# A change to a kernel

A Trainium2 kernel in raw Bass. Each change is traced through the code before it is run; then its result is given, and at the end why.

## The inputs

From the reference program:

~~~python
D_MODEL = 1024
BATCH = 1
SEQ = 1024
DEPTH = 1
D_MIX = D_MODEL
ATTN_WIDTH = D_MIX // 2
CONV_WIDTH = D_MIX - ATTN_WIDTH
DV = 128
N_ATTN_HEADS = ATTN_WIDTH // DV
DK = DV // 2
ROT_DIM = DK // 4
ROPE_THETA = 500000.0
Q_COLS = N_ATTN_HEADS * 2 * DK
K_COLS = N_ATTN_HEADS * 2 * DK
V_COLS = N_ATTN_HEADS * DV
IN_COLS = Q_COLS + K_COLS + V_COLS + 3 * CONV_WIDTH
CONV_K = 3
Q_BLOCK = 128
NORM_EPS = 1e-6
N_GROUPS = 4
EXPERTS_PER_GROUP = 8
N_EXPERTS = N_GROUPS * EXPERTS_PER_GROUP
TOP_K = 2
D_FF_EXPERT = D_MODEL // 2
MOE_BLOCK = 256
kernel_name = "hymba_diffattn_shortconv_hiermoe"
_drawn_inputs = setup_inputs
def setup_inputs(seed: int = 0) -> dict:
    key = jax.random.key(seed)
    ks = jax.random.split(key, 24)
    f32 = jnp.float32
    def nrm(k, shape, scale):
        return jax.random.normal(k, shape, f32) * scale
    def gain(k, shape):
        return 1.0 + 0.02 * jax.random.normal(k, shape, f32)
    x = jax.random.normal(ks[0], (BATCH, SEQ, D_MODEL), f32)
    offsets = jax.random.randint(ks[1], (BATCH, 1), 0, 1024, dtype=jnp.int32)
    positions = (offsets + jnp.arange(SEQ, dtype=jnp.int32)[None, :]).astype(jnp.int32)
    return {
        "x": x,
        "positions": positions,
        "attn_norm_gain": gain(ks[2], (DEPTH, D_MODEL)),
        "w_in": nrm(ks[3], (DEPTH, D_MODEL, IN_COLS), D_MODEL ** -0.5),
        "q_norm_gain": gain(ks[4], (DEPTH, DK)),
        "k_norm_gain": gain(ks[5], (DEPTH, DK)),
        "lambda_q1": nrm(ks[6], (DEPTH, DK), 0.1),
        "lambda_k1": nrm(ks[7], (DEPTH, DK), 0.1),
        "lambda_q2": nrm(ks[8], (DEPTH, DK), 0.1),
        "lambda_k2": nrm(ks[9], (DEPTH, DK), 0.1),
        "subln_gain": gain(ks[10], (DEPTH, DV)),
        "conv_w": nrm(ks[11], (DEPTH, CONV_K, CONV_WIDTH), CONV_K ** -0.5),
        "conv_out_gain": gain(ks[12], (DEPTH, CONV_WIDTH)),
        "w_out": nrm(ks[13], (DEPTH, D_MIX, D_MODEL), D_MIX ** -0.5),
        "ffn_norm_gain": gain(ks[14], (DEPTH, D_MODEL)),
        "w_group_router": nrm(ks[15], (DEPTH, D_MODEL, N_GROUPS), D_MODEL ** -0.5),
        "w_expert_router": nrm(ks[16], (DEPTH, N_GROUPS, D_MODEL, EXPERTS_PER_GROUP), D_MODEL ** -0.5),
        "w_gate": nrm(ks[17], (DEPTH, N_EXPERTS, D_MODEL, D_FF_EXPERT), D_MODEL ** -0.5),
        "w_up": nrm(ks[18], (DEPTH, N_EXPERTS, D_MODEL, D_FF_EXPERT), D_MODEL ** -0.5),
        "w_down": nrm(ks[19], (DEPTH, N_EXPERTS, D_FF_EXPERT, D_MODEL), D_FF_EXPERT ** -0.5),
    }
def setup_inputs(seed=0):
    import zlib
    import numpy as np
    out = dict(_drawn_inputs(seed))
    spreads = {}
    factors = {'q_norm_gain': 3.172,
     'k_norm_gain': 3.496,
     'lambda_q1': 2.882,
     'lambda_k2': 6.07,
     'subln_gain': 11.991,
     'conv_out_gain': 10.747,
     'ffn_norm_gain': 6.108}
    for name, (base, spread) in spreads.items():
        noise = np.random.default_rng([zlib.crc32(name.encode()), seed]).standard_normal(out[name].shape)
        drawn = base * np.exp(spread * noise) if base else spread * noise
        out[name] = __import__('jax').numpy.asarray(drawn.astype(out[name].dtype))
    for name, factor in factors.items():
        out[name] = (out[name] * factor).astype(out[name].dtype)
    return out
~~~

## The kernel

This version passes the check below. Parts that the changes do not touch are left out, as marked.

~~~python
from contextlib import ExitStack
import concourse.bass as bass
from concourse import mybir
F32 = mybir.dt.float32
F32R = mybir.dt.float32r
BF16 = mybir.dt.bfloat16
U32 = mybir.dt.uint32
I32 = mybir.dt.int32
ALU = mybir.AluOpType
ACT = mybir.ActivationFunctionType
AX = mybir.AxisListType
P = 128
T = 1024
D = 1024
NT = T // P
KC = D // P
HEADS = 4
DV = 128
DK = 64
UNITS = 24
UNIT_AFTER = (4, 5, 6, 6, 7, 7, 9, 11, 13, 14, 15, 15, 17, 19, 21, 22, 23, 23, 24, 25, 26, 28, 31, 31)
TILES = (3, 7, 6, 5, 4, 2, 1, 0)
FIRST = 5
EARLY = ((), (0,), (1,), (2,), (3, 4), (5,), (6,), ())
CONV = 512
CT = CONV // P
ROT = 16
THETA = 500000.0
EPS = 1e-6
GROUPS = 4
PER_GROUP = 8
E = GROUPS * PER_GROUP
FF = 512
FC = FF // P
TOP_K = 2
COL_Q, COL_K, COL_V, COL_B, COL_C, COL_U = 0, 512, 1024, 1536, 2048, 2560
LAMBDA_INIT = 0.2
MASKED = -1e30
SLOTS = 96
MORE = (T - 1) // SLOTS
SPARE = (T * TOP_K - E) // SLOTS
# ... lines 42 to 48 stand in the diff
    for e in range(E):
        order += [(e, q) for q in range(4)]
        order += [(e - 1, q) for q in (4, 5)] if e >= 1 else []
    return order + [(E - 1, q) for q in (4, 5)]
ORDER = tile_order()
PLACE = {tile: i for i, tile in enumerate(ORDER)}
class Shared:
    pass
class Order:
    def __init__(self, eng, sem):
        self.eng, self.sem, self.n, self.start, self.i, self.steps = eng, sem, 0, 0, None, 0
    def value(self, n):
        return self.start + n if self.i is None else self.i * self.steps + (self.start + n)
    def mark(self, ins):
        ins.then_inc(self.sem, 1)
        self.n += 1
        return self.n
    def wait(self, n):
        self.eng.wait_ge(self.sem, self.value(n))
    def then(self, ins):
        self.wait(self.mark(ins))
    def enter(self, i, steps):
        self.start, self.n, self.i, self.steps = self.start + self.n, 0, i, steps
    def leave(self, times):
        assert self.n == self.steps, (self.n, self.steps)
        self.start, self.n, self.i = self.start + times * self.steps, 0, None
def layer_kernel(nc, x, positions, attn_norm_gain, w_in, q_norm_gain, k_norm_gain, lambda_q1,
                 lambda_k1, lambda_q2, lambda_k2, subln_gain, conv_w, conv_out_gain, w_out,
                 ffn_norm_gain, w_group_router, w_expert_router, w_gate, w_up, w_down, out):
    ctx = ExitStack()
    with ctx:
# ... lines 80 to 83 left out
        def at(name, kb, shape, dtype=F32):
            return nc.alloc_sbuf_tensor_at(name, shape, dtype, offset=base + int(kb * KB))
        ps = ctx.enter_context(nc.psum_tensor("banks", [P, 8, 512], F32))
        def sem(name):
            return ctx.enter_context(nc.semaphore(name))
        xn2_rows = nc.dram_tensor("xn2_rows", [T, D], F32, kind="Internal").ap()
        out_rows = out.rearrange("b t d -> (b t) d")
        x_rows = x.rearrange("b t d -> (b t) d")
        ident = at("ident", 0, [P, P])
# ... lines 93 to 107 left out
        pos_i = at("pos_i", 4.03125, [P, NT], I32)
# ... lines 109 to 124 left out
        x_stage = [at(f"x_stage{t}", 76 + 8 * (NT - 1 - t), [P, D]) for t in range(NT)]
        xn = [at(f"xn{b}", 72 + 8 * b, [P, D]) for b in range(2)]
        gain1_c = at("gain1_c", 3.8125, [P, KC])
        squares = at("squares", 96, [P, D])
# ... lines 129 to 143 left out
        wo_hi = [at(f"wo_hi{n}", 40 - 32 * n, [P, CT, D], F32R) for n in range(2)]
        wo_lo = [at(f"wo_lo{n}", 56 - 32 * n, [P, CT, D], F32R) for n in range(2)]
        wo_raw = [at(f"wo_raw{n}", 56 - 32 * n, [P, CT, D]) for n in range(2)]
        probs = [at(f"probs{b}", 152 + 4 * b, [P, T]) for b in range(2)]
        probs1 = at("probs_m1", 160, [P, T])
        q_dup = [at(f"q_dup{b}", 1.5 + b, [P, 2, 2, DK]) for b in range(2)]
        mapsT = at("mapsT", 164, [P, NT, P])
        qt_hi = [at(f"qt_hi{b}", 168 + b, [P, 2, P], F32R) for b in range(2)]
        qt_lo = [at(f"qt_lo{b}", 170 + b, [P, 2, P], F32R) for b in range(2)]
        ma_hi = [at(f"ma_hi{b}", 172 + 2 * b, [P, HEADS, P], F32R) for b in range(2)]
        ma_lo = [at(f"ma_lo{b}", 180 + 2 * b, [P, HEADS, P], F32R) for b in range(2)]
        mc_hi = at("mc_hi", 176, [P, CT, P], F32R)
        mc_lo = at("mc_lo", 178, [P, CT, P], F32R)
        h_sb = [at(f"h_sb{b}", 184 + 4 * b, [P, D]) for b in range(2)]
        hn = at("hn", 192, [P, KC, P])
        hnT = at("hnT", 196, [P, KC, P])
        gain2 = at("gain2", 200, [P, D])
        w_route = at("w_route", 204, [P, KC, GROUPS + E])
        logits = at("logits", 205.25, [P, 2, GROUPS + E])
        in_slot = [at(f"in_slot{k}", 153 + 4 * k, [P, NT, SLOTS]) for k in range(TOP_K)]
        entry = [at(f"entry{k}", 161 + 4 * k, [P, NT, 2, E]) for k in range(TOP_K)]
        places_a = at("places_a", 153, [P, TOP_K, FIRST, E])
        chosen_a = at("chosen_a", 157, [P, FIRST, E], BF16)
        o_sb = [at(f"o_sb{b}", 6.5 + 0.5 * b, [P, DV]) for b in range(2)]
        o_sq = at("o_sq", 5, [P, DV])
        qk_ss = at("qk_ss", 206.53125, [P, 2, 4])
        qk_rstd = at("qk_rstd", 206.5625, [P, 2, 4])
        neg_max = at("neg_max", 206.59375, [P, 2, 2])
        sums = at("sums", 206.625, [P, 4, 2])
        inv_sums = at("inv_sums", 206.6875, [P, 4, 2])
        ratio = at("ratio", 206.75, [P, 2])
        o_ss = at("o_ss", 206.78125, [P, 2])
# ... lines 176 to 200 stand in the diff
        place_1 = place(at, kept, "place_1", [P, TOP_K, E])
        place_2 = at("place_2", 5, [P, TOP_K, 2, E])
        iota_f = place(at, kept, "iota_f", [P, E])
        key = place(at, kept, "key", [P, E])
        el = place(at, kept, "el", [P, E])
        cnt = place(at, kept, "cnt", [P, E])
        sum_a = place(at, kept, "sum_a", [P, E], BF16)
        weight = place(at, kept, "weight", [P, TOP_K, NT])
        slot = place(at, kept, "slot", [P, TOP_K, NT])
        tok = place(at, kept, "tok", [P, NT])
        group_max = place(at, kept, "group_max", [P, 1])
        low = place(at, kept, "low", [P, 1])
        top = place(at, kept, "top", [P, TOP_K])
        shifted_g = place(at, kept, "shifted_g", [P, GROUPS])
        outside = place(at, kept, "outside", [P, GROUPS])
        gate_sum = place(at, kept, "gate_sum", [P, NT])
        ratio_2 = place(at, kept, "ratio_2", [P, NT])
        gate_all = place(at, kept, "gate_all", [P, NT])
        gain2_c = place(at, kept, "gain2_c", [P, KC])
        iota_b = at("iota_b", 1.5, [P, SPARE])
        full = at("full", 1.625, [P, MORE])
        table_parts = sem("table_parts")
        table_summed = sem("table_summed")
        loaded = [sem(f"loaded{r}") for r in range(RING)]
        hi_ready = sem("hi_ready")
        lo_ready = sem("lo_ready")
        used = sem("used")
        def load_part(eng, e, q, buffer, done):
            if q < 4:
                rows_of = (w_gate, w_up)[q % 2][0, bass.ds(e, 1)].rearrange("a (p c) n -> p (a c) n", c=KC)
                eng.dma_start(buffer[:].rearrange("p (c n) -> p c n", c=4),
                              rows_of[:, 4 * (q // 2):4 * (q // 2) + 4, :]).then_inc(done, 16)
            else:
                rows_of = w_down[0, bass.ds(e, 1)].rearrange("a (p c) n -> p (a c) n", c=FC)
                eng.dma_start(buffer[:].rearrange("p (c n) -> p c n", c=2),
                              rows_of[:, 2 * (q - 4):2 * (q - 4) + 2, :]).then_inc(done, 16)
        def load_tile(eng, i):
            e, q = ORDER[i]
            load_part(eng, e, q, raw[i % RING], loaded[i % RING])
        def landed(i):
            return 16 * (i // RING + 1)
        s = Shared()
        s.ps, s.ident, s.ident_b, s.causal_b, s.before_b, s.ones_b = ps, ident, ident_b, causal_b, before_b, ones_b
        s.x_rows, s.positions, s.attn_norm_gain, s.w_in = x_rows, positions, attn_norm_gain, w_in
        s.q_norm_gain, s.k_norm_gain, s.subln_gain = q_norm_gain, k_norm_gain, subln_gain
        s.lambdas = (lambda_q1, lambda_k1, lambda_q2, lambda_k2)
        s.conv_w, s.conv_out_gain, s.w_out, s.ffn_norm_gain = conv_w, conv_out_gain, w_out, ffn_norm_gain
        s.w_group_router, s.w_expert_router, s.out_rows, s.xn2_rows = w_group_router, w_expert_router, out_rows, xn2_rows
        s.cos2, s.sin2, s.qk_gain, s.conv_taps, s.sub_gain = cos2, sin2, qk_gain, conv_taps, sub_gain
# ... lines 250 to 265 left out
        s.at, s.in_slot, s.entry, s.places_a, s.chosen_a = at, in_slot, entry, places_a, chosen_a
        s.hot, s.place_1, s.iota_f, s.key, s.el, s.sum_a = hot, place_1, iota_f, key, el, sum_a
        s.place_2 = place_2
        s.iota_r, s.tok, s.weight, s.slot = iota_r, tok, weight, slot
        s.group_max, s.low, s.top, s.shifted_g, s.outside = group_max, low, top, shifted_g, outside
        s.gate_sum, s.ratio_2, s.gate_all, s.gain2_c = gate_sum, ratio_2, gate_all, gain2_c
        s.cnt, s.iota_b, s.full, s.rows = cnt, iota_b, full, rows
        s.hi_ready, s.w_lo, s.raw, s.w_hi, s.lo_ready = hi_ready, w_lo, raw, w_hi, lo_ready
        s.loaded, s.table_parts, s.table_summed, s.table_i = loaded, table_parts, table_summed, table_i
        s.table_w = table_w
        s.spare_n, s.spare_e, s.idx_spare = spare_n, spare_e, idx_spare
        s.w_spare, s.y_sb, s.hidT_hi, s.rT_hi, s.silu = w_spare, y_sb, hidT_hi, rT_hi, silu
        s.hidT_lo, s.rT_lo, s.hid, s.spare_xT = hidT_lo, rT_lo, hid, spare_xT
# ... lines 279 to 282 left out
def front(nc, sem, s, later, spare):
    ps = s.ps
    ident, ident_b, causal_b = s.ident, s.ident_b, s.causal_b
# ... lines 286 to 369 left out
    counted = sem("counted")
# ... lines 371 to 373 left out
    dve_own = sem("dve_own")
# ... lines 375 to 446 left out
    def routed_at(i):
        return ps[:, 5 if i < NT - 2 else 4, 128:128 + GROUPS + E]
# ... lines 449 to 461 left out
    with nc.Block() as block:
        @block.sync
        def _(sp):
# ... lines 465 to 521 left out
            with nc.allow_non_contiguous_dma(reason="the routers' narrow weights"):
                sp.dma_start(s.gain2_c[:], s.ffn_norm_gain[0].rearrange("(c p) -> p c", p=P)).then_inc(route_in, 16)
                sp.dma_start(s.w_route[:, :, 0:GROUPS], s.w_group_router[0].rearrange("(c p) g -> p c g", p=P)).then_inc(route_in, 16)
                for g in range(GROUPS):
                    sp.dma_start(s.w_route[:, :, GROUPS + g * PER_GROUP:GROUPS + (g + 1) * PER_GROUP],
                                 s.w_expert_router[0, g].rearrange("(c p) e -> p c e", p=P)).then_inc(route_in, 16)
            sp.wait_ge(conv_mean, 2)
            sp.dma_start(s.gain2[:], s.ffn_norm_gain[0:1, :].to_broadcast([P, D])).then_inc(gain2_in, 16)
# ... lines 530 to 552 left out
            for i in range(CONV_KEYS[1] + 1, RING):
# ... lines 554 to 560 left out
        def _(pool):
            own = Order(pool, pool_own)
            def rstd_x(t):
                pool.wait_ge(x_squared, t + 1)
                own.then(pool.tensor_scalar(s.ss_x[:, t:t + 1], s.ss_x[:, t:t + 1], 1.0 / D, EPS, ALU.mult, ALU.add))
# ... lines 566 to 622 left out
            own.mark(pool.memset(ident[:], 0.0))
            own.then(pool.memset(s.neg_half[:], -0.5))
            pool.affine_select(out=ident[:], in_=ident[:], compare_op=ALU.not_equal, fill=1.0, base=0,
# ... lines 626 to 655 left out
            def route_constants():
# ... lines 657 to 661 left out
                pool.wait_ge(route_in, 16 * (2 + GROUPS))
                pool.tensor_tensor(s.w_route[:], s.w_route[:], s.gain2_c[:].unsqueeze(2).to_broadcast([P, KC, GROUPS + E]),
# ... lines 664 to 686 left out
            for e in range(2):
                pool.indirect_dma_start(
                    out=s.rows[e][:].rearrange("p c q -> p (c q)"), out_offset=None, in_=s.xn2_rows,
                    in_offset=bass.IndirectOffsetOnAxis(ap=s.table_i[:, e:e + 1], axis=0),
                    bounds_check=last_row, oob_is_err=False).then_inc(s.rows_in[e], 16)
            iota(s.iota_b[:], [[1, SPARE]], 0).then_inc(route_consts, 1)
# ... lines 693 to 698 left out
        def _(act):
# ... lines 700 to 789 left out
            def square_h(i):
# ... lines 791 to 794 left out
                act.activation(s.hn[:].rearrange("p c q -> p (c q)"), s.h_sb[b][:], ACT.Square, scale=D ** -0.5,
                               accum_out=s.h_ss[:, b:b + 1]).then_inc(h_squared, 1)
            def square_last_h(n):
# ... lines 798 to 803 left out
                act.activation(s.hn[:].rearrange("p c q -> p (c q)")[:, half_cols(n)], s.h_sb[b][:, half_cols(n)], ACT.Square,
                               scale=D ** -0.5, accum_out=s.h_ss[:, c:c + 1]).then_inc(h_squared, 1)
# ... lines 806 to 821 left out
            def exponent_gates(i):
                act.wait_ge(shifted, 2 * i + 1)
                act.activation(s.shifted_g[:], s.shifted_g[:], ACT.Exp, accum_out=s.gate_sum[:, i:i + 1]).then_inc(gate_exp, 1)
            def exponent_top(i):
                act.wait_ge(shifted, 2 * i + 2)
                act.activation(s.ratio_2[:, i:i + 1], s.ratio_2[:, i:i + 1], ACT.Exp).then_inc(gate_exp, 1)
# ... lines 828 to 831 left out
            def split_hi(i):
                act.wait_ge(s.loaded[i], s.landed(i))
                act.copy(s.w_hi[i][:], s.raw[i][:]).then_inc(s.hi_ready, 1)
# ... lines 835 to 948 left out
        def _(dve):
# ... lines 950 to 1089 left out
            low, top, key, el = s.low[:], s.top, s.key, s.el
            def choose_group(i):
                gates = s.logits[:, i % 2, 0:GROUPS]
# ... lines 1093 to 1097 left out
                do(dve.tensor_reduce(s.group_max[:], gates, axis=AX.X, op=ALU.max))
                dve.tensor_tensor(s.shifted_g[:], gates, s.group_max[:].to_broadcast([P, GROUPS]), sub).then_inc(shifted, 1)
                do(dve.scalar_tensor_tensor(key[:, 0:GROUPS], gates, s.group_max[:], s.iota_f[:, 0:GROUPS], lt, add))
                do(dve.tensor_reduce(low, key[:, 0:GROUPS], axis=AX.X, op=ALU.min))
                do(dve.tensor_tensor(s.outside[:], key[:, 0:GROUPS], low.to_broadcast([P, GROUPS]), gt))
                by_group = lambda a: a.rearrange("p (g e) -> p g e", g=GROUPS)
                do(dve.scalar_tensor_tensor(by_group(el[:]), s.outside[:].unsqueeze(2).to_broadcast([P, GROUPS, PER_GROUP]), MASKED,
                                            by_group(s.logits[:, i % 2, GROUPS:]), mul, add))
            def choose_first(i):
                do(dve.tensor_reduce(top[:, 0:1], el[:], axis=AX.X, op=ALU.max))
                do(dve.scalar_tensor_tensor(key[:], el[:], top[:, 0:1], s.iota_f[:], lt, add))
                do(dve.tensor_reduce(low, key[:], axis=AX.X, op=ALU.min))
                do(dve.tensor_tensor(s.hot[:, 0, i, :], key[:], low.to_broadcast([P, E]), eq))
            def choose_second(i):
                do(dve.scalar_tensor_tensor(el[:], s.hot[:, 0, i, :], 2 * MASKED, el[:], mul, add))
                do(dve.tensor_reduce(top[:, 1:2], el[:], axis=AX.X, op=ALU.max))
                dve.tensor_tensor(s.ratio_2[:, i:i + 1], top[:, 1:2], top[:, 0:1], sub).then_inc(shifted, 1)
                do(dve.scalar_tensor_tensor(key[:], el[:], top[:, 1:2], s.iota_f[:], lt, add))
                do(dve.tensor_reduce(low, key[:], axis=AX.X, op=ALU.min))
                dve.tensor_tensor(s.hot[:, 1, i, :], key[:], low.to_broadcast([P, E]), eq).then_inc(chosen, 1)
            def weigh_tokens(i, i1=None):
                c = slice(i, i1 or i + 1)
                dve.wait_ge(gate_exp, 2 * (i1 or i + 1))
                do(dve.scalar_tensor_tensor(s.gate_all[:, c], s.ratio_2[:, c], 1.0, s.gate_sum[:, c], add, mul))
                do(dve.reciprocal(s.weight[:, 0, c], s.gate_all[:, c]))
                do(dve.tensor_tensor(s.weight[:, 1, c], s.weight[:, 0, c], s.ratio_2[:, c], mul))
            def fill_entries(i0, i1):
                n = i1 - i0
                for k in range(TOP_K):
# ... lines 1127 to 1129 left out
            def sum_first():
                dve.wait_ge(chosen, FIRST)
                do(dve.tensor_tensor(s.chosen_a[:], s.hot[:, 0, 0:FIRST, :], s.hot[:, 1, 0:FIRST, :], add))
                do(dve.reduce_sum(key[:], s.chosen_a[:].rearrange("p t e -> p e t"), axis=AX.X))
                dve.tensor_copy(s.sum_a[:], key[:]).then_inc(summed_a, 1)
            def place_first():
                dve.wait_ge(counted, 1)
                for k in range(TOP_K):
# ... lines 1138 to 1140 left out
            def slots_first():
                for k in range(TOP_K):
                    own.mark(dve.tensor_tensor(s.in_slot[k][:, 0:FIRST, :], s.slot[:, k, 0:FIRST].unsqueeze(2).to_broadcast([P, FIRST, SLOTS]),
                                               s.iota_r[:].unsqueeze(1).to_broadcast([P, FIRST, SLOTS]), eq))
            def place_tile(i):
                dve.wait_ge(counted, i - FIRST + 2)
                do(dve.tensor_tensor(s.place_1[:], s.hot[:, :, i, :], count_cols(i).unsqueeze(1).to_broadcast([P, TOP_K, E]), mul))
                do(dve.reduce_sum(s.slot[:, :, i:i + 1], s.place_1[:].unsqueeze(2), axis=AX.X))
                for k in range(TOP_K):
                    own.mark(dve.tensor_tensor(s.in_slot[k][:, i, :], s.iota_r[:], s.slot[:, k, i:i + 1].to_broadcast([P, SLOTS]), eq))
            def place_last():
# ... lines 1152 to 1154 left out
                do(dve.tensor_tensor(s.place_2[:], s.hot[:, :, i0:NT, :], cols.unsqueeze(1).to_broadcast([P, TOP_K, n, E]), mul))
                do(dve.reduce_sum(s.slot[:, :, i0:NT], s.place_2[:], axis=AX.X))
                for k in range(TOP_K):
# ... lines 1158 to 1189 left out
            def split_lo(i):
                dve.wait_ge(s.hi_ready, i + 1)
                dve.tensor_tensor(s.w_lo[i % RING][:], s.raw[i % RING][:], s.w_hi[i % HI][:].bitcast(F32),
# ... lines 1193 to 1334 left out
            do(dve.tensor_scalar(s.table_i[:, 0:E], ps[0:SLOTS, 3, 0:E], float(NO_TOKEN), None, add))
            dve.sem_inc(table_ready, 1)
            do(dve.tensor_copy(s.table_w[:, 0:E], ps[0:SLOTS, 3, E:2 * E]))
# ... lines 1338 to 1345 left out
        def _(pe):
            def turn_x(t):
# ... lines 1348 to 1351 left out
                for c in range(KC):
                    ins = pe.transpose(ps[:, a + c // 4, (c % 4) * P:(c % 4 + 1) * P], s.xn[t % 2][:, c * P:(c + 1) * P], ident[:])
                ins.then_inc(xn_turned, 1)
            def turn_first_x():
                a, _ = x_banks(0)
                for n in range(2):
                    pe.wait_ge(xn_ready, n + 1)
                    for c in range(4 * n, 4 * n + 4):
                        ins = pe.transpose(ps[:, a + n, c % 4 * P:(c % 4 + 1) * P], s.xn[0][:, c * P:(c + 1) * P], ident[:])
# ... lines 1361 to 1377 left out
            def multiply_unit(n, chunks=range(KC)):
# ... lines 1379 to 1384 left out
                o, w_hi, w_lo = ps[:, 2 + n % 2, :], s.c_hi[j % 2], s.c_lo[j % 2]
                for c in chunks:
# ... lines 1387 to 1389 left out
                    ins = pe.matmul(o, w_lo[:, c, :], s.xT_hi[half][:, c, :], start=False, stop=(c == KC - 1))
                if KC - 1 in chunks:
                    ins.then_inc(unit_done, 1)
            def turn_k(p):
# ... lines 1394 to 1398 left out
                for m in range(2):
                    ins = pe.transpose(ps[:, 6 + p % 2, m * P:(m + 1) * P], s.k_tm[p % 2][:, m, :, :].rearrange("p e d -> p (e d)"), ident[:])
# ... lines 1401 to 1413 left out
            def turn_q(g):
# ... lines 1415 to 1420 left out
                for m in range(2):
                    ins = pe.transpose(ps[:, 5, 256 + m * P:256 + (m + 1) * P], s.q_dup[g % 2][:, m, :, :].rearrange("p e d -> p (e d)"), ident[:])
# ... lines 1423 to 1448 left out
            def turn_maps(g, part):
# ... lines 1450 to 1460 left out
                for j in range(4 * part, min(t + 1, 4 * part + 4)):
                    ins = pe.transpose(ps[:, 4, (j % 4) * P:(j % 4 + 1) * P], s.probs[g % 2][:, j * P:(j + 1) * P], ident[:])
                ins.then_inc(mapsB_turned if part else mapsA_turned, 1)
            def turn_o(g):
# ... lines 1465 to 1472 left out
                pe.transpose(o_turned_at(g), s.o_sb[g % 2][:], ident[:]).then_inc(o_turned, 1)
# ... lines 1474 to 1516 left out
            def turn_h(i, part):
# ... lines 1518 to 1526 left out
                for c in range(4):
                    ins = pe.transpose(ps[:, h_bank(i, part), c * P:(c + 1) * P], s.h_sb[i % 2][:, (4 * part + c) * P:(4 * part + c + 1) * P], ident[:])
# ... lines 1529 to 1548 left out
            def count_tile(i):
# ... lines 1550 to 1552 left out
                for b in range(FIRST, i):
                    for k in range(TOP_K):
                        pe.matmul(o, s.ones_b[:], s.hot[:, k, b, :], start=False, stop=False)
                for k in range(TOP_K):
                    ins = pe.matmul(o, s.before_b[:], s.hot[:, k, i, :], start=False, stop=(k == TOP_K - 1))
                ins.then_inc(counted, 1)
            def count_all():
                pe.matmul(ps[:, 1, CNT], s.ones_b[:], s.sum_a[:], start=True, stop=False)
                for b in range(FIRST, NT):
                    for k in range(TOP_K):
                        ins = pe.matmul(ps[:, 1, CNT], s.ones_b[:], s.hot[:, k, b, :], start=False, stop=(b == NT - 1 and k == TOP_K - 1))
                ins.then_inc(counted, 1)
            def sum_table(i0, i1):
                for i in range(i0, i1):
                    for k in range(TOP_K):
                        ins = pe.matmul(ps[0:SLOTS, 3, 0:2 * E], s.in_slot[k][:, i, :], s.entry[k][:, i, :, :].rearrange("p a b -> p (a b)"),
                                        start=(i == 0 and k == 0), stop=(i == NT - 1 and k == TOP_K - 1))
# ... lines 1570 to 1642 left out
            pe.wait_ge(counted, 1)
            count_tile(FIRST)
            route_tile(NT - 2, None)
            multiply_out(NT - 1, 2)
            multiply_out(NT - 1, 3)
            turn_h(NT - 1, 0)
            route_tile(NT - 1, None, (0,))
            turn_h(NT - 1, 1)
            route_tile(NT - 1, None, (1,))
            count_tile(NT - 2)
            pe.wait_ge(placed, 1)
            sum_table(0, FIRST + 1)
            count_tile(NT - 1)
            pe.wait_ge(placed, 2)
            sum_table(FIRST + 1, NT)
            count_all()
            pe.wait_ge(logits_copied, NT)
            pe.wait_ge(s.hi_ready, 2)
            for n in range(WARM):
                pe.matmul(ps[:, 2, :], s.w_hi[1][:, 0:P], s.w_hi[0][:, 0:512], start=True, stop=True)
            later.tensor(pe)
            spare.tensor(pe)
def place(at, rooms, name, shape, dtype=F32):
    n = 1
    for d in shape[1:]:
        n *= d
    size = -(-n * (2 if dtype == BF16 else 4) // 32) / 32
    room = [r for r in rooms if r[0] + size <= r[1]][0]
    room[0] += size
    return at(name, room[0] - size, shape, dtype)
def spare_rooms(s):
    small = [[1.75, 3.5], [6.5, 8.0], [201.0, 205.2]]
    large = [[8.0, 72.0]]
    x = Shared()
    x.ends = place(s.at, small, "ends", [P, E])
    x.extra = place(s.at, small, "extra", [P, E])
    x.over = place(s.at, small, "over", [P, E, MORE])
    x.ones_e = place(s.at, small, "ones_e", [P, E])
    x.starts = place(s.at, small, "starts", [P, E])
    x.spare_f = place(s.at, small, "spare_f", [P, SPARE])
    x.first = place(s.at, small, "first", [P, TOP_K * NT])
    x.nth = place(s.at, small, "nth", [P, TOP_K * NT])
    x.later = place(s.at, small, "later", [P, TOP_K * NT])
    x.table_f = place(s.at, small, "table_s", [SLOTS, 2, SPARE])
    x.in_block = place(s.at, large, "in_block", [P, TOP_K * NT, SPARE])
    x.entry = place(s.at, large, "entry_s", [P, TOP_K * NT, 2, SPARE])
    x.in_slot = place(s.at, large, "in_slot_s", [P, TOP_K * NT, SLOTS])
    x.passed = place(s.at, large, "passed", [P, SPARE, E])
    x.which = place(s.at, large, "which", [P, TOP_K * NT, E])
    x.beyond = place(s.at, large, "beyond", [P, TOP_K * NT, MORE])
    return x
def spare_count(dve, do, s, x):
    mul, add = ALU.mult, ALU.add
    row = lambda a, k, m: a.unsqueeze(1).to_broadcast([P, k, m])
    col = lambda a, k, m: a.unsqueeze(2).to_broadcast([P, k, m])
    do(dve.tensor_tensor(x.over[:], col(s.cnt[:], E, MORE), row(s.full[:], E, MORE), ALU.is_gt))
    do(dve.reduce_sum(x.extra[:], x.over[:], axis=AX.X))
    do(dve.memset(x.ones_e[:], 1.0))
    do(dve.tensor_tensor_scan(x.ends[:], x.ones_e[:], x.extra[:], 0.0, mul, add))
    do(dve.tensor_copy(s.spare_n[:], x.ends[:, E - 1:E]))
def spare_places(dve, do, s, x):
    mul, add, sub = ALU.mult, ALU.add, ALU.subtract
    row = lambda a, k, m: a.unsqueeze(1).to_broadcast([P, k, m])
    col = lambda a, k, m: a.unsqueeze(2).to_broadcast([P, k, m])
    do(dve.tensor_tensor(x.starts[:], x.ends[:], x.extra[:], sub))
    do(dve.tensor_tensor(x.passed[:], row(x.ends[:], SPARE, E), col(s.iota_b[:], SPARE, E), ALU.is_le))
    do(dve.reduce_sum(x.spare_f[:], x.passed[:], axis=AX.X))
    do(dve.tensor_scalar(s.spare_e[:], x.spare_f[:], E - 1.0, None, ALU.min))
def spare_choices(dve, do, s, x):
    n = TOP_K * NT
# ... lines 1713 to 1725 left out
def spare_parts(dve, do, s, x):
    n = TOP_K * NT
# ... lines 1728 to 1731 left out
    do(dve.tensor_tensor(x.in_block[:], col(x.first[:], n, SPARE), s.iota_b[:].unsqueeze(1).to_broadcast([P, n, SPARE]), eq))
    for k in range(TOP_K):
        part = slice(k * NT, (k + 1) * NT)
        do(dve.tensor_tensor(x.entry[:, part, 0, :], x.in_block[:, part, :], col(s.tok[:], NT, SPARE), mul))
    do(dve.tensor_tensor(x.entry[:, :, 1, :], x.in_block[:], col(flat(s.weight[:]), n, SPARE), mul))
def spare_columns(dve, do, s, x):
    do(dve.tensor_copy(x.table_f[:], s.ps[0:SLOTS, 3, 0:2 * SPARE].rearrange("p (a b) -> p a b", a=2)))
    do(dve.tensor_scalar(s.table_i[:, E:], x.table_f[:, 0, :], float(NO_TOKEN), None, ALU.add))
    do(dve.tensor_copy(s.table_w[:, E:], x.table_f[:, 1, :]))
def experts(nc, sem, s):
    ps = s.ps
# ... lines 1743 to 1749 left out
    hid_turned = sem("hid_turned")
# ... lines 1751 to 1772 left out
    def sync(sp):
        for i in range(RING, len(ORDER)):
            sp.wait_ge(s.used, i - RING + 1)
            s.load_tile(sp, i)
    def gpsimd(pool):
        last_row = pool.to_reg(T - 1)
        def gather(e):
            pool.wait_ge(rows_turned[1], e - 1)
            pool.indirect_dma_start(
                out=s.rows[e % 2][:].rearrange("p c q -> p (c q)"), out_offset=None, in_=s.xn2_rows,
                in_offset=bass.IndirectOffsetOnAxis(ap=s.table_i[:, e:e + 1], axis=0),
                bounds_check=last_row, oob_is_err=False).then_inc(rows_in[e % 2], 16)
        def scatter(e):
# ... lines 1786 to 1788 left out
            pool.indirect_dma_start(
                out=s.out_rows, out_offset=bass.IndirectOffsetOnAxis(ap=s.table_i[:, e:e + 1], axis=0),
                in_=s.y_sb[e % 2][:], in_offset=None, bounds_check=last_row, oob_is_err=False,
# ... lines 1792 to 1799 left out
    def scalar(act):
        def split_hi(i):
            if i >= HI:
                act.wait_ge(s.loaded[i % RING], s.landed(i))
                act.wait_ge(s.used, i - HI + 1)
                act.copy(s.w_hi[i % HI][:], s.raw[i % RING][:]).then_inc(s.hi_ready, 1)
# ... lines 1806 to 1808 left out
        def activate(e):
            act.wait_ge(s.used, PLACE[e, 2] + 1)
            act.activation(s.silu[:], ps[0:SLOTS, gate_banks(e), :], ACT.Silu).then_inc(silu_ready, 1)
        def round_hid(e):
            act.wait_ge(hid_turned, e + 1)
            act.copy(s.hidT_hi[e % 2][:], turned_hid()).then_inc(hT_hi_ready, 1)
        def copy_y(e):
# ... lines 1816 to 1818 left out
            act.copy(s.y_sb[e % 2][:].rearrange("p (a n) -> p a n", a=2), ps[0:SLOTS, 2:4, :]).then_inc(y_ready, 1)
# ... lines 1820 to 1826 left out
                if p == (1 if t == 1 else 0) and 1 <= t:
                    round_rows(t, 1)
                    activate(t - 1)
                if p == 3 and t + 1 < E:
                    round_rows(t + 1, 0)
                if p == 2 and t >= 2:
                    copy_y(t - 2)
                if p == 3 and 1 <= t:
                    round_hid(t - 1)
        split_hi(tile_of(E, 4))
        activate(E - 1)
        split_hi(tile_of(E, 5))
        round_hid(E - 1)
        copy_y(E - 2)
        act.wait_ge(s.used, PLACE[E - 1, 5] + 1)
        act.wait_ge(scattered, (E - 2) * 16)
        act.copy(s.y_sb[(E - 1) % 2][:, 0:512], ps[0:SLOTS, down_bank(E - 1), :]).then_inc(y_ready, 1)
    def vector(dve):
        own = Order(dve, spare_steps)
        def split_lo(i):
            if i >= AHEAD:
                dve.wait_ge(s.hi_ready, i + 1)
                dve.tensor_tensor(s.w_lo[i % RING][:], s.raw[i % RING][:], s.w_hi[i % HI][:].bitcast(F32),
                                  ALU.subtract).then_inc(s.lo_ready, 1)
        def low_rows(e, n):
            dve.wait_ge(rT_hi_ready, 2 * e + n + 1)
            dve.tensor_tensor(s.rT_lo[e % 2][:, half(n), :], turned_rows(e, n), s.rT_hi[e % 2][:, half(n), :].bitcast(F32),
                              ALU.subtract).then_inc(rT_lo_ready, 1)
# ... lines 1855 to 1861 stand in the diff
        def low_hid(e):
            dve.wait_ge(hT_hi_ready, e + 1)
            dve.tensor_tensor(s.hidT_lo[e % 2][:], turned_hid(), s.hidT_hi[e % 2][:].bitcast(F32),
                              ALU.subtract).then_inc(hT_lo_ready, 1)
        for t in range(E):
            for p in range(6):
                i = tile_of(t, p)
                if t == 0 and p == 0:
                    low_rows(0, 0)
                    low_rows(0, 1)
                if i is not None:
                    split_lo(i)
                if p == (1 if t == 1 else 0) and 1 <= t < E:
                    low_rows(t, 1)
                if p == 1 and 1 <= t <= E:
                    hidden(t - 1)
                if p == 3 and t + 1 < E:
                    low_rows(t + 1, 0)
                if p == 3 and 1 <= t <= E:
                    low_hid(t - 1)
                if p == 2 and t == SPARE_TURN:
                    spare_count(dve, own.then, s, sp_tab)
                    dve.sem_inc(spare_counted, 1)
        hidden(E - 1)
        split_lo(tile_of(E, 4))
        low_hid(E - 1)
        split_lo(tile_of(E, 5))
        dve.wait_ge(s.used, PLACE[E - 1, 5] + 1)
        dve.wait_ge(scattered, (E - 2) * 16)
        dve.wait_ge(y_ready, E - 1)
        dve.tensor_copy(s.y_sb[(E - 1) % 2][:, 512:1024], ps[0:SLOTS, down_bank(E - 1) + 1, :]).then_inc(y_ready, 1)
    def tensor(pe):
        def turn_rows(e, n):
            if n == 0:
                pe.wait_ge(rows_in[e % 2], (e // 2 + 1) * 16)
            if e >= 1:
                pe.wait_ge(rT_lo_ready, 2 * e + n)
            for c in range(KC // 2):
                ins = pe.transpose(ps[:, rows_bank(e, n), c * P:c * P + SLOTS], s.rows[e % 2][:, n * KC // 2 + c, :], s.ident[0:SLOTS, 0:SLOTS])
            ins.then_inc(rows_turned[n], 1)
        def turn_hid(e):
            pe.wait_ge(hid_ready, e + 1)
            pe.wait_ge(rT_lo_ready, 2)
# ... lines 1905 to 1911 stand in the diff
            if q == 0:
                pe.wait_ge(rT_lo_ready, 2 * e + 1)
            if q == 2:
                pe.wait_ge(rT_lo_ready, 2 * e + 2)
            pe.wait_ge(s.lo_ready, i + 1)
            hi = s.w_hi[i % HI][:].rearrange("p (c n) -> p c n", c=4)
            lo = s.w_lo[i % RING][:].rearrange("p (c n) -> p c n", c=4)
            o = ps[0:SLOTS, gate_banks(e) + q % 2, :]
            for c4 in range(4):
                c = 4 * (q // 2) + c4
                pe.matmul(o, s.rT_hi[e % 2][:, c, :], hi[:, c4, :], start=(c == 0), stop=False)
                pe.matmul(o, s.rT_hi[e % 2][:, c, :], lo[:, c4, :], start=False, stop=False)
                ins = pe.matmul(o, s.rT_lo[e % 2][:, c, :], hi[:, c4, :], start=False, stop=(c == KC - 1))
            ins.then_inc(s.used, 1)
        def down(e, q):
            i = PLACE[e, q]
            if q == 4:
                pe.wait_ge(hT_lo_ready, e + 1)
                if e == E - 1:
                    pe.wait_ge(hid_ready, e)
                elif e >= 1:
                    pe.wait_ge(y_ready, e)
            pe.wait_ge(s.lo_ready, i + 1)
            hi = s.w_hi[i % HI][:].rearrange("p (c n) -> p c n", c=2)
            lo = s.w_lo[i % RING][:].rearrange("p (c n) -> p c n", c=2)
            for c2 in range(2):
                c = 2 * (q - 4) + c2
                for n in range(2):
                    pe.matmul(ps[0:SLOTS, down_bank(e) + n, :], s.hidT_hi[e % 2][:, c, :], hi[:, c2, n * 512:(n + 1) * 512], start=(c == 0), stop=False)
                for n in range(2):
                    pe.matmul(ps[0:SLOTS, down_bank(e) + n, :], s.hidT_hi[e % 2][:, c, :], lo[:, c2, n * 512:(n + 1) * 512], start=False, stop=False)
                for n in range(2):
                    ins = pe.matmul(ps[0:SLOTS, down_bank(e) + n, :], s.hidT_lo[e % 2][:, c, :], hi[:, c2, n * 512:(n + 1) * 512], start=False, stop=(c == FC - 1))
# ... lines 1945 to 1967 left out
    x.scattered, x.y_ready, x.counted = scattered, y_ready, spare_counted
# ... lines 1969 to 1971 left out
def spare_blocks(nc, sem, s, x):
    ps = s.ps
# ... lines 1974 to 1987 left out
    def each(eng, body, first=None):
        eng.wait_ge(x.counted, 1)
        n = eng.value_load(s.spare_n[0:1, 0:1], min_val=0, max_val=SPARE)
        with eng.If(n > 0):
            if first is not None:
                first()
            with eng.Fori(0, SPARE) as i:
# ... lines 1995 to 2000 left out
    def sync(sp):
        def body(i):
            before_done(sp, i)
            e = sp.value_load(s.spare_e[0:1, bass.ds(i, 1)], min_val=0, max_val=E - 1)
            for q in range(6):
                s.load_part(sp, e, q, s.raw[q], spare_loaded[q // 2])
# ... lines 2007 to 2009 left out
    def gpsimd(pool):
        last_row = pool.to_reg(T - 1)
        def body(i):
            pool.wait_ge(spare_idx, i * 2 + 1)
            pool.sem_inc(spare_waited, 1)
            pool.indirect_dma_start(
                out=s.rows[0][:].rearrange("p c q -> p (c q)"), out_offset=None, in_=s.xn2_rows,
                in_offset=bass.IndirectOffsetOnAxis(ap=s.idx_spare[:, 0:1], axis=0),
# ... lines 2018 to 2020 left out
            pool.indirect_dma_start(
                out=s.out_rows, out_offset=bass.IndirectOffsetOnAxis(ap=s.idx_spare[:, 0:1], axis=0),
                in_=s.y_sb[0][:], in_offset=None, bounds_check=last_row, oob_is_err=False,
                compute_op=ALU.add).then_inc(x.scattered, 16)
            before_done(pool, i + 1)
        each(pool, body)
    def scalar(act):
        def body(i):
            act.wait_ge(spare_gated, i + 1)
            act.activation(s.silu[:], ps[0:SLOTS, 0, :], ACT.Silu).then_inc(spare_silu, 1)
        each(act, body)
    def vector(dve):
        own = Order(dve, x.steps)
        own.start = x.steps_done
        def tables():
            dve.wait_ge(x.scattered, E * 16)
            spare_places(dve, own.then, s, x)
            dve.sem_inc(spare_known, 1)
            spare_choices(dve, own.then, s, x)
            spare_parts(dve, own.then, s, x)
            dve.sem_inc(s.table_parts, 1)
            dve.wait_ge(s.table_summed, 2)
            spare_columns(dve, own.then, s, x)
        def body(i):
            before_done(dve, i)
            dve.tensor_copy(s.idx_spare[:], s.table_i[:, bass.ds(i + E, 1)]).then_inc(spare_idx, 1)
            dve.tensor_copy(s.w_spare[:], s.table_w[:, bass.ds(i + E, 1)]).then_inc(spare_idx, 1)
            dve.wait_ge(spare_turned, i + 1)
            dve.tensor_copy(s.spare_xT[:].rearrange("p (a c) q -> p a c q", a=2),
# ... lines 2050 to 2056 stand in the diff
            dve.wait_ge(spare_hid_turned, i + 1)
            dve.tensor_copy(s.spare_hT[:], ps[:, 6, :].rearrange("p (c q) -> p c q", q=P)[:, :, 0:SLOTS]).then_inc(spare_hT_ready, 1)
            dve.wait_ge(spare_down, i + 1)
            dve.tensor_copy(s.y_sb[0][:].rearrange("p (a n) -> p a n", a=2), ps[0:SLOTS, 2:4, :]).then_inc(spare_y, 1)
        each(dve, body, tables)
    def tensor(pe):
        def body(i):
            pe.wait_ge(spare_rows, i * 16 + 16)
            for c in range(KC):
                ins = pe.transpose(ps[:, 4 + c // 4, (c % 4) * P:(c % 4) * P + SLOTS], s.rows[0][:, c, :], s.ident[0:SLOTS, 0:SLOTS])
            ins.then_inc(spare_turned, 1)
            pe.wait_ge(spare_xT_ready, i + 1)
            for c in range(KC):
                pe.wait_ge(spare_loaded[c // 4], i * 32 + 32)
                for g in range(2):
                    w = s.raw[2 * (c // 4) + g][:].rearrange("p (c n) -> p c n", c=4)
                    ins = pe.matmul(ps[0:SLOTS, g, :], s.spare_xT[:, c, :], w[:, c % 4, :], start=(c == 0), stop=(c == KC - 1))
# ... lines 2074 to 2080 stand in the diff
                pe.wait_ge(spare_loaded[2], i * 32 + 32)
                w = s.raw[4 + c // 2][:].rearrange("p (c n) -> p c n", c=2)
                for n in range(2):
                    ins = pe.matmul(ps[0:SLOTS, 2 + n, :], s.spare_hT[:, c, :], w[:, c % 2, n * 512:(n + 1) * 512],
                                    start=(c == 0), stop=(c == FC - 1))
            ins.then_inc(spare_down, 1)
        def sum_spare():
            pe.wait_ge(s.table_parts, 1)
            for j in range(TOP_K * NT):
                ins = pe.matmul(ps[0:SLOTS, 3, 0:2 * SPARE], x.in_slot[:, j, :],
                                x.entry[:, j, :, :].rearrange("p a b -> p (a b)"),
                                start=(j == 0), stop=(j == TOP_K * NT - 1))
            ins.then_inc(s.table_summed, 1)
        each(pe, body, sum_spare)
    y = Shared()
    y.sync, y.gpsimd, y.scalar, y.vector, y.tensor = sync, gpsimd, scalar, vector, tensor
    return y
_INS = ["x", "positions", "attn_norm_gain", "w_in", "q_norm_gain", "k_norm_gain", "lambda_q1",
        "lambda_k1", "lambda_q2", "lambda_k2", "subln_gain", "conv_w", "conv_out_gain", "w_out",
        "ffn_norm_gain", "w_group_router", "w_expert_router", "w_gate", "w_up", "w_down"]
def kernel(**inputs):
    import numpy as _np
    import concourse.bacc as _bacc
    from concourse import mybir as _mybir
    from concourse.bass_utils import run_bass_kernel_spmd as _run
    nc = _bacc.Bacc("TRN2", target_bir_lowering=False, num_devices=1)
    arrays, args = {}, []
    for name in _INS:
        a = _np.ascontiguousarray(inputs[name])
        arrays[f"in_{name}"] = a
        args.append(nc.dram_tensor(f"in_{name}", a.shape, _mybir.dt.from_np(a.dtype), kind="ExternalInput").ap())
    args.append(nc.dram_tensor("out_0", (1, T, D), _mybir.dt.float32, kind="ExternalOutput").ap())
# ... lines 2113 to 2115 left out
~~~

## The check

Each version is built for the chip and then run in the instruction-level simulator with its race detector on. The run must end, and the outputs must be finite and agree with the reference within bounds. A version can fail by a data race, a semaphore race, a deadlock, NaN or inf, wrong values, a read of memory that it has not written, or a refusal by the build. The simulator fills memory that was never written with NaN and refuses most reads of bytes that still belong to an earlier tile. The race detector takes semaphore waits and drains, with what follows from them, as order. Queue order serves between TensorE's matmuls and transposes, except in the row-tile case below; on another engine it does not order a compute instruction's write after an earlier compute instruction's read, whatever the distance. It also counts as data races, when nothing orders them, two engines on one PSUM bank and 32-partition quadrant, reads included; two matmuls from different row tiles of one tiling mode into one bank and quadrant; and two Pool instructions in which different Q7 cores both read or both write the same 16 partitions, the cores being counted from each operand's start partition. A wait on an engine's compute instruction covers its earlier compute instructions. Most reads of SBUF or PSUM bytes last written under another tensor's name are refused, padding included.

## Change 1, to the kernel above

~~~diff
--- before.py
+++ after.py
@@ -42,7 +42,7 @@
 BLOCKS = E + SPARE
 NO_TOKEN = T
 KB = 1024
-RING = 15
+RING = 16
 HI = 4
 def tile_order():
     order = []
@@ -176,25 +176,26 @@
         o_rstd = at("o_rstd", 206.8125, [P, 2])
         h_ss = at("h_ss", 206.84375, [P, 2])
         h_rstd = at("h_rstd", 206.875, [P, 2])
-        raw = [at(f"raw{r}", 8 + 8 * ((r + 8) % RING), [P, 2048]) for r in range(RING)]
-        w_lo = [at(f"wlo{r}", 8 + 8 * ((r + 8) % RING), [P, 2048], F32R) for r in range(RING)]
+        home = lambda r: 8 + 8 * ((r + 8) % (RING - 1)) if r < RING - 1 else 198.625
+        raw = [at(f"raw{r}", home(r), [P, 2048]) for r in range(RING)]
+        w_lo = [at(f"wlo{r}", home(r), [P, 2048], F32R) for r in range(RING)]
         w_hi = [at(f"whi{k}", 128 + 8 * k, [P, 2048], F32R) for k in range(HI)]
         rows = [at(f"rows{b}", 160 + 4 * b, [SLOTS, KC, P]) for b in range(2)]
         rT_hi = [at(f"rT_hi{b}", 168 + 3 * b, [P, KC, SLOTS], F32R) for b in range(2)]
         rT_lo = [at(f"rT_lo{b}", 174 + 3 * b, [P, KC, SLOTS], F32R) for b in range(2)]
-        hid = [at(f"hid{b}", 180 + 2 * b, [SLOTS, FC, P]) for b in range(2)]
-        hidT_hi = [at(f"hidT_hi{b}", 184 + 1.5 * b, [P, FC, SLOTS], F32R) for b in range(2)]
-        hidT_lo = [at(f"hidT_lo{b}", 187 + 1.5 * b, [P, FC, SLOTS], F32R) for b in range(2)]
-        silu = at("silu", 190, [SLOTS, FF])
-        y_sb = [at(f"y_sb{b}", 192 + 4 * b, [SLOTS, D]) for b in range(2)]
-        table_i = at("table_i", 200, [SLOTS, BLOCKS], U32)
-        table_w = at("table_w", 200.25, [SLOTS, BLOCKS])
+        hid = at("hid", 180, [SLOTS, FC, P])
+        hidT_hi = [at(f"hidT_hi{b}", 182 + 1.5 * b, [P, FC, SLOTS], F32R) for b in range(2)]
+        hidT_lo = [at(f"hidT_lo{b}", 185 + 1.5 * b, [P, FC, SLOTS], F32R) for b in range(2)]
+        silu = at("silu", 188, [SLOTS, FF])
+        y_sb = [at(f"y_sb{b}", 190 + 4 * b, [SLOTS, D]) for b in range(2)]
+        table_i = at("table_i", 198, [SLOTS, BLOCKS], U32)
+        table_w = at("table_w", 198.25, [SLOTS, BLOCKS])
         spare_xT = at("spare_xT", 168, [P, KC, SLOTS])
         spare_hT = at("spare_hT", 171, [P, FC, SLOTS])
-        idx_spare = at("idx_spare", 200.5, [SLOTS, 1], U32)
-        w_spare = at("w_spare", 200.53125, [SLOTS, 1])
-        spare_n = at("spare_n", 200.5625, [P, 1], I32)
-        spare_e = at("spare_e", 200.59375, [P, SPARE], I32)
+        idx_spare = at("idx_spare", 198.5, [SLOTS, 1], U32)
+        w_spare = at("w_spare", 198.53125, [SLOTS, 1])
+        spare_n = at("spare_n", 198.5625, [P, 1], I32)
+        spare_e = at("spare_e", 198.59375, [P, SPARE], I32)
         kept = [[4.0625, 5.0], [5.5, 6.5], [205.5625, 206.5]]
         hot = place(at, kept, "hot", [P, TOP_K, NT, E], BF16)
         iota_r = place(at, kept, "iota_r", [P, SLOTS])
@@ -1855,7 +1856,9 @@
         def hidden(e):
             dve.wait_ge(silu_ready, e + 1)
             dve.wait_ge(s.used, PLACE[e, 3] + 1)
-            dve.scalar_tensor_tensor(s.hid[e % 2][:].rearrange("s c p -> s p c"),
+            if e >= 1:
+                dve.wait_ge(hid_turned, e)
+            dve.scalar_tensor_tensor(s.hid[:].rearrange("s c p -> s p c"),
                                      s.silu[:].rearrange("s (p c) -> s p c", c=FC), s.table_w[:, e:e + 1],
                                      ps[0:SLOTS, gate_banks(e) + 1, :].rearrange("s (p c) -> s p c", c=FC),
                                      ALU.mult, ALU.mult).then_inc(hid_ready, 1)
@@ -1905,7 +1908,7 @@
             if e >= 1:
                 pe.wait_ge(hT_lo_ready, e)
             for c in range(FC):
-                ins = pe.transpose(ps[:, 5, c * P:c * P + SLOTS], s.hid[e % 2][:, c, :], s.ident[0:SLOTS, 0:SLOTS])
+                ins = pe.transpose(ps[:, 5, c * P:c * P + SLOTS], s.hid[:, c, :], s.ident[0:SLOTS, 0:SLOTS])
             ins.then_inc(hid_turned, 1)
         def gate_up(e, q):
             i = PLACE[e, q]
@@ -2050,7 +2053,7 @@
                             ps[:, 4:6, :].rearrange("p a (c q) -> p a c q", q=P)[:, :, :, 0:SLOTS]).then_inc(spare_xT_ready, 1)
             dve.wait_ge(spare_silu, i + 1)
             dve.wait_ge(spare_idx, i * 2 + 2)
-            dve.scalar_tensor_tensor(s.hid[0][:].rearrange("s c p -> s p c"),
+            dve.scalar_tensor_tensor(s.hid[:].rearrange("s c p -> s p c"),
                                      s.silu[:].rearrange("s (p c) -> s p c", c=FC), s.w_spare[:],
                                      ps[0:SLOTS, 1, :].rearrange("s (p c) -> s p c", c=FC),
                                      ALU.mult, ALU.mult).then_inc(spare_hid, 1)
@@ -2074,7 +2077,7 @@
             ins.then_inc(spare_gated, 1)
             pe.wait_ge(spare_hid, i + 1)
             for c in range(FC):
-                ins = pe.transpose(ps[:, 6, c * P:c * P + SLOTS], s.hid[0][:, c, :], s.ident[0:SLOTS, 0:SLOTS])
+                ins = pe.transpose(ps[:, 6, c * P:c * P + SLOTS], s.hid[:, c, :], s.ident[0:SLOTS, 0:SLOTS])
             ins.then_inc(spare_hid_turned, 1)
             pe.wait_ge(spare_hT_ready, i + 1)
             for c in range(FC):
~~~

### Trace

1. The hunks in order.
   - `RING` goes from 15 to 16. This touches `load_tile`, `landed`, the `loaded` semaphores and the front loop `for i in range(CONV_KEYS[1] + 1, RING)`.
   - `raw` and `w_lo` take addresses from `home(r)`. The first 15 stay, and buffer 15 is at 198.625.
   - `hid` becomes a single buffer at 180. `hidT_hi`, `hidT_lo`, `silu`, `y_sb`, `table_i`, `table_w` and four spare scalars move down by 2 KiB or so.
   - `hidden(e)` gains `dve.wait_ge(hid_turned, e)` and writes `s.hid`.
   - `turn_hid`, the spare vector body and the spare tensor body use `s.hid`.

2. Ring arithmetic. For r = 0..14, `(RING - 1)` is 15, so r = 0 is at 72, r = 6 at 120, r = 7 at 8 and r = 14 at 64, as before. `ORDER` has 32 * 6 = 192 tiles. Tile 16 goes into raw[0] and waits `used >= 1`, which tile 0 supplies. Tile 100 goes into raw[4] and waits `used >= 85`, meaning tile 84 is consumed. Tile 191 goes into raw[15] and waits `used >= 176`, meaning tile 175 is consumed. `landed(16)` is 32 and `landed(191)` is 16 * 12 = 192. One semaphore per slot remains. The ring counting closes.

3. Single `hid`. Could `hidden(e)` overwrite bytes that the PE still reads? `hidden(0)` has no wait and no prior transpose. `hidden(1)` waits `hid_turned >= 1`, incremented by the last transpose of `turn_hid(0)`. `hidden(31)` waits for 31. Each `turn_hid` increments once, and a wait on the last transpose covers the earlier ones. Could this cycle? `turn_hid(e - 1)` waits for `hid_ready >= e`, `rT_lo_ready >= 2` and the shown `hT_lo_ready >= e - 1`. These come from `hidden(e - 1)`, the opening low rows and `low_hid(e - 2)`, all earlier on the DVE than `hidden(e)`. Moreover `low_hid(e - 1)` already needs `hT_hi_ready >= e`, which follows `hid_turned >= e`, and the DVE issues it before `hidden(e)`. No cycle appears.

4. The spare block writes `s.hid` once per trip. Before trip i + 1 the DVE has waited on `spare_hid_turned >= i + 1`, so the old transposes are over. The first trip follows the expert loop's `low_hid(E - 1)`. This closes.

5. Moved buffers, by size. `hid` is 2 KiB, 180 to 182. The hidT_hi pair takes 182 to 185, hidT_lo 185 to 188, `silu` 188 to 190 and `y_sb` 190 to 198. `table_i` has 53 columns, 212 bytes, so it fits 198 to 198.25, and `table_w` fits 198.25 to 198.5. `spare_e` is 21 * 4 = 84 bytes from 198.59375, ending near 198.676, which is past 198.625 where raw[15] begins. `spare_places` writes it only after `x.scattered >= E * 16`, and the spare blocks load only raw[0] to raw[5]. So that overlap is in space and not in time.

6. raw[15] spans 198.625 to 206.625, since 2048 fp32 values are 8 KiB. Residents of that range that the diff leaves in place:
   - `hnT` 196 to 200, `gain2` 200 to 204, `w_route` 204 to 205.125 (8 * 36 * 4 = 1152 bytes), `logits` 205.25 to 205.53125;
   - the third `kept` room, 205.5625 to 206.5;
   - `qk_ss`, `qk_rstd` and `neg_max` below 206.625.

7. What lands in the third room? `hot` is 1024 bytes and takes 5.5 to 6.5. `iota_r` goes 4.0625 to 4.4375, `place_1` to 4.6875, `iota_f` to 4.8125, `key` to 4.9375. `el` needs 0.125 and 4.9375 + 0.125 exceeds 5.0, so it goes to 205.5625. `cnt` follows at 205.6875. `sum_a` (64 bytes) fits at 4.9375. Then `weight` is at 205.8125, `slot` at 205.875, `tok` at 205.9375, and `group_max`, `low`, `top`, `shifted_g`, `outside`, `gate_sum`, `ratio_2`, `gate_all` and `gain2_c` run to 206.25. All lie inside raw[15].

8. Do the `spare_rooms` also collide? The 201 room could. `ends`, `extra`, `over` (32 * 10 * 4 = 1280 bytes), `ones_e` and `starts` fill 1.75 to 3.5 exactly. `spare_f` through `table_s` take 6.5 to 6.96875. Nothing reaches 201.

9. When is raw[15] written? Tile 15 is now the last trip of the SP loop inside `front`. The loop's waits are in lines left out and the diff does not alter them. SP's other late loads in `front`, tiles 7 to 14, fill 8 to 72, the place of `wo_hi` and `wo_lo`. Those waits need only cover the output projection and older users, and the diff adds none for the routing buffers.

10. On the PE, `multiply_out(NT - 1, 3)` is followed by `route_tile(NT - 1, ...)`, which uses `w_route`, then by `count_tile`, `sum_table` and `count_all`. The DVE meanwhile writes `el`, `low`, `top`, `shifted_g`, `slot` and `weight` for tile 7, and ACT writes `gate_sum` and `ratio_2`. A DMA of expert weights into 198.625 to 206.625, released by the end of the projection, is ordered with none of these. The Trainium skill's DMA page says a semaphore wait is made by the issuing sequencer before dispatch. No printed SP wait names `chosen`, `counted`, `placed` or `gate_exp` ahead of this load.

11. Would a late wait in the hidden loop save it? `cnt` carries the global counts and `spare_count` reads it at `SPARE_TURN` in the expert loop. By `spare_parts`, `tok` and `weight` are read again after all experts. Tile 15 is expert 2's q = 1 tile in the order (e = 0: 4 tiles, e = 1: 6, e = 2 from 10).

12. Correction to step 11: `ORDER` has e = 0 at 0 to 3, e = 1 at 4 to 9 and e = 2 at 10 to 15, so tile 15 is (1, 5). Its use comes early, and tile 31 reloads the same bytes. `tok` and `weight` are therefore weight data by the spare tables, and a read of them is one under another name. That holds on every schedule that reaches it, whatever the front loop waits for.

13. Weighing. Ring counts and the single `hid` close. The new home of raw[15] overlies live routing state. The load from SP in the front meets unordered reads and writes of `w_route`, `logits`, `el`, `weight`, `slot` and others first. Should hidden waits order all of that, the later read of `cnt` or `tok` would be refused as another tensor's data. The forecast is a data race, with the stale-name read as the runner-up.

Verdict before the run: it fails with a data race (chance of passing: 3 in 100).

### Result

The version failed with a data race.

~~~text
RaceCondition: Single-core race (core 0)
WRITE(raw15_178) without proper synchronization with prior op WRITE(cnt_228) which is DVE instruction #877, but this WRITE is only synchronized with DVE instructions through #875. The current op is SDMA packets on HWDGE queue of SP (qSPDynamicHW) engines 0,1,2,3,4,5,6,7,8,9,10,11,12,13,14,15 (#95 on engine 0).
Prior Instruction I-5702 : DVE TensorCopy wait:S[counted]>=5 out=[dt.float32@cnt_228_set:[[32, 128], [1, 32]]] in=[dt.float32@banks_set+768:[[4096, 128], [1, 32]]]  update:S[dve_own]++1
Current Instruction I-415 :  SP DMACopy out=[dt.float32@raw15_178_set:[[2048, 128], [1, 2048]]] in=[dt.float32@in_w_down_set+526336:[[4096, 128], [1, 2048]]] queue=qSPDynamicHW mode=Copy oob_is_err=True cce_op=AluOpType.bypass single_packet=False ant_dge_precooked=True  update:S[loaded15]+=16
~~~

## Trying a fix

Steps 7 and 10 found it: `cnt`, placed at 205.6875, lies inside `raw[15]`. The DVE copy #877 waiting `counted >= 5` is unordered with SP's load I-415, synchronized only through #875. A repair must rehome lasting state and hold tile 15 until routing ends.

~~~diff
--- before.py
+++ after.py
@@ -177,5 +177,5 @@
         h_ss = at("h_ss", 206.84375, [P, 2])
         h_rstd = at("h_rstd", 206.875, [P, 2])
-        home = lambda r: 8 + 8 * ((r + 8) % (RING - 1)) if r < RING - 1 else 198.625
+        home = lambda r: 8 + 8 * ((r + 8) % (RING - 1)) if r < RING - 1 else 198
         raw = [at(f"raw{r}", home(r), [P, 2048]) for r in range(RING)]
         w_lo = [at(f"wlo{r}", home(r), [P, 2048], F32R) for r in range(RING)]
@@ -189,13 +189,14 @@
         silu = at("silu", 188, [SLOTS, FF])
         y_sb = [at(f"y_sb{b}", 190 + 4 * b, [SLOTS, D]) for b in range(2)]
-        table_i = at("table_i", 198, [SLOTS, BLOCKS], U32)
-        table_w = at("table_w", 198.25, [SLOTS, BLOCKS])
+        table_i = at("table_i", 7, [SLOTS, BLOCKS], U32)
+        table_w = at("table_w", 7.25, [SLOTS, BLOCKS])
         spare_xT = at("spare_xT", 168, [P, KC, SLOTS])
         spare_hT = at("spare_hT", 171, [P, FC, SLOTS])
-        idx_spare = at("idx_spare", 198.5, [SLOTS, 1], U32)
-        w_spare = at("w_spare", 198.53125, [SLOTS, 1])
-        spare_n = at("spare_n", 198.5625, [P, 1], I32)
-        spare_e = at("spare_e", 198.59375, [P, SPARE], I32)
-        kept = [[4.0625, 5.0], [5.5, 6.5], [205.5625, 206.5]]
+        idx_spare = at("idx_spare", 206, [SLOTS, 1], U32)
+        w_spare = at("w_spare", 206.03125, [SLOTS, 1])
+        spare_n = at("spare_n", 206.0625, [P, 1], I32)
+        spare_e = at("spare_e", 206.09375, [P, SPARE], I32)
+        kept = [[4.0625, 5.0], [5.5, 6.5], [206.1875, 206.5]]
+        routing = [[205.5625, 206.0]]
         hot = place(at, kept, "hot", [P, TOP_K, NT, E], BF16)
         iota_r = place(at, kept, "iota_r", [P, SLOTS])
@@ -204,5 +205,5 @@
         iota_f = place(at, kept, "iota_f", [P, E])
         key = place(at, kept, "key", [P, E])
-        el = place(at, kept, "el", [P, E])
+        el = place(at, routing, "el", [P, E])
         cnt = place(at, kept, "cnt", [P, E])
         sum_a = place(at, kept, "sum_a", [P, E], BF16)
@@ -210,13 +211,13 @@
         slot = place(at, kept, "slot", [P, TOP_K, NT])
         tok = place(at, kept, "tok", [P, NT])
-        group_max = place(at, kept, "group_max", [P, 1])
-        low = place(at, kept, "low", [P, 1])
-        top = place(at, kept, "top", [P, TOP_K])
-        shifted_g = place(at, kept, "shifted_g", [P, GROUPS])
-        outside = place(at, kept, "outside", [P, GROUPS])
-        gate_sum = place(at, kept, "gate_sum", [P, NT])
-        ratio_2 = place(at, kept, "ratio_2", [P, NT])
-        gate_all = place(at, kept, "gate_all", [P, NT])
-        gain2_c = place(at, kept, "gain2_c", [P, KC])
+        group_max = place(at, routing, "group_max", [P, 1])
+        low = place(at, routing, "low", [P, 1])
+        top = place(at, routing, "top", [P, TOP_K])
+        shifted_g = place(at, routing, "shifted_g", [P, GROUPS])
+        outside = place(at, routing, "outside", [P, GROUPS])
+        gate_sum = place(at, routing, "gate_sum", [P, NT])
+        ratio_2 = place(at, routing, "ratio_2", [P, NT])
+        gate_all = place(at, routing, "gate_all", [P, NT])
+        gain2_c = place(at, routing, "gain2_c", [P, KC])
         iota_b = at("iota_b", 1.5, [P, SPARE])
         full = at("full", 1.625, [P, MORE])
@@ -553,4 +554,6 @@
             sp.wait_ge(s.rows_in[0], 16)
             for i in range(CONV_KEYS[1] + 1, RING):
+                if i == RING - 1:
+                    sp.wait_ge(table_ready, 1)
                 s.load_tile(sp, i)
             later.sync(sp)
@@ -1673,5 +1676,5 @@
     return at(name, room[0] - size, shape, dtype)
 def spare_rooms(s):
-    small = [[1.75, 3.5], [6.5, 8.0], [201.0, 205.2]]
+    small = [[1.75, 3.5], [6.5, 7.0]]
     large = [[8.0, 72.0]]
     x = Shared()
~~~

`raw[15]` now spans 198 to 206. `cnt`, `weight`, `slot` and `tok` end at 206.46875, and the routing scratch underneath is dead once `table_ready` follows the table sum. The tables take the bytes of `o_sb[1]`, whose transposes precede that sum. Spare scratch ends at 6.96875. The risks are a left-out reader of the routing scratch, a left-out resident of 7.0 to 7.5, and SP work after the loop that `table_ready` needs. Passing is more likely than not. Chance of passing: 72 in 100.

The patched version passed the check.

The run confirms the new layout together with the wait; it was not run on a chip. Moving `cnt` out of raw[15] removes the reported pair; moving `weight`, `slot` and `tok` keeps their values for later reads. But "hold tile 15 until routing ends" asks for more than the repair needs: the load already followed DVE #875. The diff's context shows `sp.wait_ge(s.rows_in[0], 16)` before the loop, and the gather it waits for reads `table_i`, which the DVE writes before it raises `table_ready`. So the added `table_ready` wait likely repeats an order already there; the Pool wait in between is in lines left out. No run tested the patch without it. `spare_rooms` no longer offers 201.0 to 205.2 under raw[15], where, as step 8 found, nothing was placed.

## Why change 1 failed

The rule is the check's: two overlapping writes, one by a DMA and one by a compute engine, need an order that comes from waits or drains. The copy into `cnt` follows `count_all`, and the SP load waits for nothing that late. In the kernel before the change no raw buffer lay above 128, so nothing overwrote `cnt`.

A chip would be harmed too, from the code: if the DMA lands last it destroys counts that `spare_count` reads later, and if the copy lands last it puts counts into the expert's weights. The Trainium skill's DMA page gives ordering only by completion semaphores, with the wait made before issue. Not run on a chip.

The trace in hindsight. The forecast of the trace was right. Steps 6 and 7 decided it by placing `cnt` under raw[15]; step 11 saw its later read.

Step 10 is false in "is ordered with none of these": the message shows order through DVE #875, two before the copy. Step 13 goes as far with "unordered reads and writes of `w_route`, `logits`, `el`"; the reported pair is the write of `cnt`. Step 11's "expert 2's q = 1 tile" was corrected by step 12 to (1, 5).

Steps 9 and 10 guessed at left-out SP waits, and guessed wrong: the load is not "released by the end of the projection". The fix's diff shows the wait on `s.rows_in[0]` ahead of the loop, and that gather needs the summed table. The load is still unordered with the copy into `cnt`, which comes after the table's columns. The second fault, late reads of `tok` and `weight`, never showed in a run; the patched version moves both out of raw[15].

To carry over. When a ring grows into a region held by small earlier buffers, compute each one's placed address and its last write and last read, and separate those finished before the early load from those, like `cnt`, written or read after it.
